# A change to a kernel

A Trainium2 kernel in raw Bass. Each change is traced through the code before it is run; then its result is given, and at the end why.

## The inputs

From the reference program:

~~~python
D_MODEL = 1024
BATCH = 1
SEQ = 1024
DEPTH = 1
GRID_W = 64
CTX_LEN = 256
H_A = 8
KV_A = 2
G_A = H_A // KV_A
DH_A = 64
WINDOW = 128
BLOCK = 128
BAND = BLOCK + 2 * WINDOW
H_B = 8
NOPE_B = 64
ROPE_B = 32
V_B = 64
Q_RANK = 384
KV_RANK = 256
MLA_SCALE = (NOPE_B + ROPE_B) ** -0.5
W_QA = H_A * DH_A
W_KA = KV_A * DH_A
W_VA = KV_A * DH_A
IN_WIDTHS = (W_QA, W_KA, W_VA, Q_RANK, KV_RANK, ROPE_B)
IN_DIM = sum(IN_WIDTHS)
SPLIT_POINTS = tuple(int(v) for v in np.cumsum(IN_WIDTHS)[:-1])
MIX_DIM = H_A * DH_A + H_B * V_B
N_EXPERTS = 16
CAP_FACTOR = 2
D_FF = 512
ROPE_BASE = 10000.0
EPS = 1e-6
CHUNK = 64
GDN_HEADS = 4
GDN_DK = 128
GDN_DV = 128
GDN_CONV = 4
ATT_HEADS = 8
ATT_DH = 64
ATT_BAND = 9
REL_CLIP = 128
D_FF_2 = 2816
FFN_CONV = 3
KEY_A = GDN_HEADS * GDN_DK
VAL_A = GDN_HEADS * GDN_DV
WIDTH_B = ATT_HEADS * ATT_DH
IN_SIZES = (KEY_A, KEY_A, VAL_A, VAL_A, GDN_HEADS, GDN_HEADS,
            WIDTH_B, WIDTH_B, WIDTH_B, D_MODEL, D_MODEL)
D_IN = sum(IN_SIZES)
def setup_inputs(seed=0):
    out = dict(first_inputs(seed))
    for name, value in second_inputs(seed + 1).items():
        if name != "x":
            out[name + "_2"] = value
    return out
def setup_inputs(seed=0):
    import zlib
    import numpy as np
    out = dict(_drawn_inputs(seed))
    spreads = {}
    factors = {'ctx': 2.696,
     'b_mod': 6.66,
     'norm_attn': 8.0,
     'norm_ffn': 6.896,
     'sink': 8.0,
     'q_norm': 8.0,
     'kv_norm': 8.0,
     'w_q_up': 2.856,
     'norm_mix_w_2': 4.714,
     'gdn_norm_w_2': 7.558,
     'norm_ffn_w_2': 13.36,
     'conv_ffn_b_2': 14.256,
     'norm_final_w_2': 7.48,
     'rel_bias_2': 3.419}
    for name, (base, spread) in spreads.items():
        noise = np.random.default_rng([zlib.crc32(name.encode()), seed]).standard_normal(out[name].shape)
        drawn = base * np.exp(spread * noise) if base else spread * noise
        out[name] = __import__('jax').numpy.asarray(drawn.astype(out[name].dtype))
    for name, factor in factors.items():
        out[name] = (out[name] * factor).astype(out[name].dtype)
    return out
~~~

## The kernel

This version passes the check below. Parts that the changes do not touch are left out, as marked.

~~~python
import numpy as np
import concourse.bass as bass
from concourse import mybir
F32 = mybir.dt.float32
BF16 = mybir.dt.bfloat16
U32 = mybir.dt.uint32
I32 = mybir.dt.int32
ALU = mybir.AluOpType
ACT = mybir.ActivationFunctionType
AX = mybir.AxisListType
P = 128
D = 1024
KD = D // P
SEQ, CTX = 1024, 256
NT, NC = SEQ // P, CTX // P
# ... lines 16 to 18 left out
NEG = -1e30
# ... lines 20 to 26 left out
NE, CAP, FF = 16, 128, 512
KF = FF // P
GH, GDK = 4, 128
CHUNK = 64
HS, DS = 8, 64
LEAD = 512
# ... lines 33 to 36 left out
        self.eng, self.sem, self.n = eng, sem, 0
    def put(self, ins):
        ins.then_inc(self.sem, 1)
        self.n += 1
# ... lines 41 to 50 left out
        self.words = (nc.sbuf_usable_end - self.base) // 32 * 8
        self.mine = []
    def sem(self, name):
        self.mine.append(self.nc.alloc_semaphore(name))
        return self.mine[-1]
# ... lines 56 to 61 left out
    def area(self, name, at, *shape, dtype=F32, parts=P):
        n = int(np.prod(shape)) * (2 if dtype == BF16 else 4) // 4
        assert at + n <= self.words, (name, at, n, self.words)
        return self.nc.alloc_sbuf_tensor_at(name, [parts, *shape], dtype, offset=self.base + 4 * at)
    def bank(self, b, n=BANK):
        return self.ps[:, BANK * b:BANK * b + n]
# ... lines 68 to 110 left out
    squared, rooted, inverted, normed, turned, by_act, by_dve = (
        c.sem(f"rows_{s}") for s in ("squared", "rooted", "inverted", "normed", "turned", "by_act", "by_dve"))
# ... lines 113 to 191 left out
def project_in(c, k, d, x, junk, slab, part):
# ... lines 193 to 195 left out
    mm, vec, copied, sq, scaled, sd, rs, link, turn = (c.sem(f"in_{s}") for s in
                                                       ("product", "rotated", "copied", "squares", "scaled", "root", "recip", "banks", "link"))
    squared, rooted, inverted, normed, turned, by_act, by_dve = (
        c.sem(f"late_rows_{s}") for s in ("squared", "rooted", "inverted", "normed", "turned", "by_act", "by_dve"))
# ... lines 200 to 213 left out
    with nc.Block(no_gpsimd_drain=True) as block:
# ... lines 215 to 226 left out
            def turn(slot):
                for i in (2 * slot, 2 * slot + 1):
                    t0, n, q = groups[i]
                    pe.wait_ge(normed, t0 + n - 4)
                    if i >= 2:
                        pe.wait_ge((by_act, by_dve)[i % 2], i // 2)
                    for j in range(n):
                        last = nc.tensor.transpose(bank_of(i)[:, P * j:P * j + P], x[:, t0 - 4 + j, P * q:P * q + P], k.ident[:, :])
                    last.then_inc(turned, 1)
# ... lines 236 to 318 left out
            def turned_out(slot):
                i = 2 * slot + 1
                dve.wait_ge(turned, i + 1)
                scale, shift = factors(i)
                nc.vector.tensor_scalar(target(i), bank_of(i), scale, shift, ALU.mult, ALU.add).then_inc(by_dve, 1)
# ... lines 324 to 354 left out
        def _(act):
# ... lines 356 to 363 left out
            def turned_out(slot):
                i = 2 * slot
                act.wait_ge(turned, i + 1)
                scale, shift = factors(i)
                nc.scalar.activation(target(i), bank_of(i), ACT.Identity, scale=scale, bias=shift).then_inc(by_act, 1)
            squares(4, NT)
            n_sq = 0
            for t in range(NK):
# ... lines 372 to 387 left out
                for a, n, s in parts:
                    if n_sq:
                        act.wait_ge(sq, n_sq)
                    nc.scalar.activation(junk[:, 0:n], raw[:, a:a + n], ACT.Square,
                                         scale=n ** -0.5, accum_out=k.lstat[:, 0, t, s:s + 1]).then_inc(sq, 1)
                    n_sq += 1
                act.wait_ge(sq, n_sq)
                nc.scalar.activation(k.lstat[:, 1, t, 0:len(parts)], k.lstat[:, 0, t, 0:len(parts)], ACT.Sqrt,
                                     bias=k.eps[:, 0:1]).then_inc(sd, 1)
# ... lines 397 to 466 left out
        self.masks, self.sink, self.bias = masks, sink, bias
        self.tiles = len(values[0])
def attend_pairs(c, k, name, pairs, bufs, bias_in=None, before=None):
# ... lines 470 to 485 left out
    def second(u):
        return 2 * BANK if pairs[u].tiles <= 4 else 2 * BANK - P
# ... lines 488 to 511 left out
    with nc.Block(no_gpsimd_drain=True) as block:
# ... lines 513 to 515 left out
        def _(pe):
            def turn(s, part):
                for g in of_pair[s][part]:
                    _, a, m, _, _ = pieces[g]
                    pe.wait_ge(evened, 2 * s + 1 + (a + m - 1) // pairs[s].tiles)
                    if use_of_piece[g] >= 2:
                        pe.wait_ge(*freed[use_of_piece[g] - 2])
                    for j in range(m):
                        last = nc.tensor.transpose(turn_bank(g, P * m)[:, P * j:P * j + P], tile_of(s, a + j), k.ident[:, :])
                    last.then_inc(turned, 1)
# ... lines 526 to 577 left out
        def _(dve):
# ... lines 579 to 586 left out
            for s in range(-2, n + 1):
                u = s + 2
                if u < n:
# ... lines 590 to 597 left out
                    else:
# ... lines 599 to 603 left out
                        for e in range(2):
                            step.put(nc.vector.tensor_tensor_reduce(out=pre[:, u % 2, e, 0:m], in0=scores(u, e, 0, m), in1=pair.bias[e],
                                                                    scale=1.0, scalar=NEG, op0=ALU.add, op1=ALU.max,
                                                                    accum_out=st[:, 0, e:e + 1]))
# ... lines 608 to 628 left out
        def _(act):
            for s in range(-2, n):
# ... lines 631 to 633 left out
                if u < n:
# ... lines 635 to 641 left out
                    for e in range(2):
                        nc.scalar.activation(prob[:, u % 3, e, 0:m], scores(u, e, 0, m) if pre is None else pre[:, u % 2, e, 0:m],
                                             ACT.Exp, bias=st[:, 1, e:e + 1], accum_out=st[:, 2, e:e + 1]).then_inc(exped, 1)
def attend_latent(c, k, name, heads, bufs, before=None):
# ... lines 646 to 664 left out
    def turned_out(eng, u, i):
        if i == 1:
            eng.wait_ge(out_dve, u + 1)
        else:
            eng.wait_ge(out_act, 2 * u + (1 if i == 0 else 2))
# ... lines 670 to 672 left out
    with nc.Block(no_gpsimd_drain=True) as block:
# ... lines 674 to 676 left out
        def _(pe):
            def turn(u, i):
                g = 3 * u + i
                if g >= 2:
                    turned_out(pe, (g - 2) // 3, (g - 2) % 3)
                a, m = PART[i]
                for j in range(m):
                    last = nc.tensor.transpose(turn_bank(u, i)[:, P * j:P * j + P], prob[:, u % 3, P * (a + j):P * (a + j) + P],
                                               k.ident[:, :])
                last.then_inc(turned, 1)
# ... lines 687 to 749 left out
        def _(act):
            for s in range(-2, n):
# ... lines 752 to 757 left out
                if u < n:
# ... lines 759 to 762 left out
                    nc.scalar.activation(prob[:, u % 3, :], scores(u), ACT.Exp, bias=st[:, 0, u % 2:u % 2 + 1],
                                         accum_out=st[:, 1, u % 2:u % 2 + 1]).then_inc(exped, 1)
# ... lines 765 to 767 left out
def first_attention(c, k, d, upto=99):
# ... lines 769 to 775 left out
    k.junk = k.tmp
# ... lines 777 to 779 left out
    k.tile_in = [c.kept_sem(f"tile_in{t}") for t in range(NK)]
# ... lines 781 to 859 left out
def mix_and_route(c, k, d):
    nc = c.nc
    product, gated, summed, squared, rooted, inverted, normed, turned, h_by_act, h_by_dve, logits = (
        c.sem(f"mix_{s}") for s in ("product", "gated", "summed", "squared", "rooted", "inverted", "normed", "turned", "h_by_act", "h_by_dve",
# ... lines 864 to 867 left out
    x1, xn, h2T, junk, stat = k.x1, k.xn, k.h2T, k.junk, k.stat
    aff, affT, vals, idxs, idxf, rev, cols, sel = k.route
    wg, wu, wd = k.expert_w
    rated, rows_out = c.sem("route_rated"), c.sem("route_rows_out")
    slab_in, slab_summed, slab_out, gate_made, gate_out = (c.sem(f"gate_f_{s}") for s in ("slab_in", "summed", "copied", "made", "out"))
# ... lines 873 to 875 left out
    with nc.Block(no_gpsimd_drain=True) as block:
        @block.sync
        def _(sp):
            for t in range(NT):
                sp.dma_start(x1[:, t, :], d["x"][0, P * t:P * t + P, :]).then_inc(k.tile_in[t], 16)
# ... lines 881 to 888 left out
            for t in range(NT):
                sp.wait_ge(normed, t + 1)
                sp.dma_start(k.xn_dram[P * t:P * t + P, :], xn[:, t % 4, :]).then_inc(xn_out[t % 4], 16)
                sp.dma_start(k.y_dram[P * t:P * t + P, :], x1[:, t, :]).then_inc(y_out, 16)
# ... lines 893 to 906 left out
        def _(pe):
# ... lines 908 to 914 left out
            def turn(t):
                pe.wait_ge(normed, t + 1)
                if t:
                    pe.wait_ge(h_by_act, t)
                    pe.wait_ge(h_by_dve, t)
                for q in range(KD):
                    last = nc.tensor.transpose(c.ps[:, 4 * BANK + P * q:4 * BANK + P * q + P], xn[:, t % 4, P * q:P * q + P], k.ident[:, :])
                last.then_inc(turned, 1)
# ... lines 923 to 955 left out
            for i in range(2):
                pe.wait_ge(slab_in, 16 * (i + 1))
                if i == 0:
                    pe.wait_ge(summed, 2 * NT)
# ... lines 960 to 965 left out
            for i, (at, src) in enumerate(((0, vals), (0, idxf), (32, rev[0]), (32, rev[1]))):
                last = nc.tensor.transpose(c.bank(i // 2)[:, NE * (i % 2):NE * (i % 2) + NE], src[at:at + NE, :], k.ident[at:at + NE, at:at + NE])
                last.then_inc(listed, 1)
        @block.scalar
        def _(act):
            def turned_out(t):
                act.wait_ge(turned, t + 1)
                if t >= 2:
                    act.wait_ge(rated, t - 1)
                for q in range(4):
                    last = nc.scalar.activation(h2T[:, t % 2, q, :], c.ps[:, 4 * BANK + P * q:4 * BANK + P * q + P], ACT.Identity,
                                                scale=k.scale_f[:, q:q + 1], bias=k.mod[:, 16 + q, 0:1])
                last.then_inc(h_by_act, 1)
            def exponents(b):
                act.wait_ge(shifted, b + 1)
                a = aff[:, :, 32 * b:32 * b + NE]
                nc.scalar.activation(a, a, ACT.Exp).then_inc(exped, 1)
            def routed_out(t):
                act.wait_ge(rated, t + 1)
# ... lines 985 to 1006 stand in the diff
                act.wait_ge(slab_summed, i + 1)
                nc.scalar.activation(k.gate_part[i][:, :], c.bank(i), ACT.Identity).then_inc(slab_out, 1)
# ... lines 1009 to 1012 left out
        def _(dve):
            step = Chain(dve, link)
            def mixed(half, t):
# ... lines 1016 to 1018 left out
                if half == 0:
                    dve.wait_ge(k.tile_in[t], 16 * 2)
                dve.wait_ge(product, i + 1)
                if i >= 2:
                    dve.wait_ge(summed, i - 1)
                nc.vector.tensor_tensor(tmp, c.bank(i % 4), k.gate_a[:, at], ALU.mult).then_inc(gated, 1)
                dve.wait_ge(gated, i + 1)
                nc.vector.tensor_tensor(x1[:, t, at], tmp, x1[:, t, at], ALU.add).then_inc(summed, 1)
            def turned_out(t):
                dve.wait_ge(turned, t + 1)
                if t >= 2:
                    dve.wait_ge(rated, t - 1)
                for q in range(4, 8):
                    last = nc.vector.tensor_scalar(h2T[:, t % 2, q, :], c.ps[:, 4 * BANK + P * q:4 * BANK + P * q + P], k.scale_f[:, q:q + 1],
                                                   k.mod[:, 16 + q, 0:1], ALU.mult, ALU.add)
                last.then_inc(h_by_dve, 1)
            def normed_tile(t):
                dve.wait_ge(rooted, t + 1)
                nc.vector.reciprocal(stat[:, 2, t:t + 1], stat[:, 1, t:t + 1]).then_inc(inverted, 1)
# ... lines 1038 to 1041 left out
                nc.vector.tensor_scalar(xn[:, t % 4, :], x1[:, t, :], stat[:, 2, t:t + 1], None, ALU.mult).then_inc(normed, 1)
# ... lines 1043 to 1060 left out
            for t in range(NT + 1):
                if t < NT:
                    mixed(1, t)
                if t:
                    turned_out(t - 1)
# ... lines 1066 to 1068 left out
                    soften(0, 0)
                if t == 7:
                    soften(0, 1)
# ... lines 1072 to 1084 stand in the diff
            step(nc.vector.tensor_copy(idxf[0:NE, :], idxs[0:NE, :]))
            dve.sem_inc(ranked, 1)
            dve.wait_ge(listed, 4)
            for b in range(2):
                step.put(nc.vector.tensor_copy(sel[:, b:4:2, :], c.bank(b)[:, 0:2 * NE].rearrange("p (i e) -> p i e", e=NE)))
            step.wait()
            step.put(nc.vector.tensor_tensor(k.valT[:, :], sel[:, 0, :], sel[:, 1, :], ALU.max))
            step.put(nc.vector.tensor_tensor(sel[:, 4, :], sel[:, 0, :], sel[:, 1, :], ALU.is_ge))
# ... lines 1093 to 1095 left out
def experts(c, k, d):
    nc = c.nc
    names = ("x_turned", "hidden", "h_turned", "down", "x_by_act", "x_by_dve", "silu", "gated", "h_out", "y_made", "y_added")
# ... lines 1099 to 1102 left out
    with nc.Block(no_gpsimd_drain=True) as block:
        @block.sync
        def _(sp):
            sp.dma_start(k.norm_rows[:, :], d["norm_final"]).then_inc(k.norm_rows_in, 16)
            for e in range(3, NE):
                sp.wait_ge(s["hidden"], e - 2)
                sp.dma_start(wg[e % 3][:, :, :], d["w_gate"][e]).then_inc(k.wg_in[e % 3], 16)
                sp.dma_start(wu[e % 3][:, :, :], d["w_up"][e]).then_inc(k.wg_in[e % 3], 16)
                sp.wait_ge(s["down"], e - 2)
# ... lines 1112 to 1117 stand in the diff
                nc.gpsimd.indirect_dma_start(out=x[:, e % 4, :], out_offset=None, in_=k.xn_dram,
                                             in_offset=bass.IndirectOffsetOnAxis(ap=k.idxT[:, e:e + 1], axis=0)
# ... lines 1120 to 1122 left out
            for e in range(NE):
                if e + 4 < NE:
# ... lines 1125 to 1127 left out
                if e:
                    pool.wait_ge(s["y_added"], 16 * e)
                nc.gpsimd.indirect_dma_start(out=k.y_dram, out_offset=bass.IndirectOffsetOnAxis(ap=k.idxT[:, e:e + 1], axis=0),
                                             in_=y[e % 2][:, :], in_offset=None, compute_op=ALU.add).then_inc(s["y_added"], 16)
            pool.wait_ge(s["y_added"], 16 * NE)
# ... lines 1133 to 1177 left out
        def _(act):
            def turned(e):
# ... lines 1180 to 1182 left out
                for q in range(4, 8):
                    last = nc.scalar.activation(xT[:, e % 2, q, :], c.ps[:, P * q:P * q + P], ACT.Identity,
                                                scale=k.scale_f[:, q:q + 1], bias=k.mod[:, 16 + q, 0:1])
# ... lines 1186 to 1199 left out
        def _(dve):
# ... lines 1201 to 1208 left out
            def result(e):
                dve.wait_ge(s["down"], e + 1)
                if e >= 2:
                    dve.wait_ge(s["y_added"], 16 * (e - 1))
# ... lines 1213 to 1217 left out
            for e in range(NE):
# ... lines 1219 to 1222 left out
                if e + 1 < NE:
# ... lines 1224 to 1226 left out
            result(NE - 1)
def join_blocks(c, k, d, loads, x, xw, junk, stat, hT, w_z, w_ba, ring, ring_in, ba_rows, z, w_v, T, T3):
    nc = c.nc
# ... lines 1230 to 1235 stand in the diff
    B11, B12, B21, B22 = (hT[:, 4 * a:4 * a + 4, BANK * b:BANK * b + BANK] for a in range(2) for b in range(2))
# ... lines 1237 to 1244 stand in the diff
            sp.dma_start(w_ba[:, :, :], d["w_ba"]).then_inc(k.second_in, 16)
            for i in range(2):
# ... lines 1247 to 1259 left out
            return c.ps[:, (4 + 2 * (t % 2)) * BANK + P * q:(4 + 2 * (t % 2)) * BANK + P * q + P]
        @block.scalar
# ... lines 1262 to 1267 stand in the diff
                nc.scalar.activation(stat[:, 5, t:t + 1], stat[:, 4, t:t + 1], ACT.Sqrt, bias=k.eps[:, 0:1]).then_inc(rooted2, 1)
            def turned_out(t):
                act.wait_ge(turned, t + 1)
# ... lines 1271 to 1293 stand in the diff
                if t == 5:
                    act.wait_ge(ba_made, 1)
                    nc.scalar.activation(ba_rows[:, :, :], c.ps[:, 4 * BANK:6 * BANK].rearrange("p (b n) -> p b n", b=2), ACT.Identity).then_inc(ba_out, 1)
# ... lines 1297 to 1300 left out
        def _(dve):
            def first(t):
                dve.wait_ge(k.tile_in[t], 16 * 3)
                nc.vector.tensor_tensor(xw[:, t, :], x[:, t, :], k.norm_rows[:, :], ALU.mult).then_inc(weighed, 1)
            def second(t):
                dve.wait_ge(rooted, t + 1)
                nc.vector.reciprocal(stat[:, 2, t:t + 1], stat[:, 1, t:t + 1]).then_inc(inverted, 1)
                dve.wait_ge(inverted, t + 1)
                dve.wait_ge(weighed, t + 1)
                nc.vector.tensor_scalar(x[:, t, :], xw[:, t, :], stat[:, 2, t:t + 1], None, ALU.mult).then_inc(scaled, 1)
                dve.wait_ge(weighed_sq, t + 1)
                nc.vector.scalar_tensor_tensor(stat[:, 4, t:t + 1], stat[:, 3, t:t + 1], stat[:, 2, t:t + 1], stat[:, 2, t:t + 1],
                                               ALU.mult, ALU.mult).then_inc(passed, 1)
            def third(t):
                dve.wait_ge(rooted2, t + 1)
                nc.vector.reciprocal(stat[:, 6, t:t + 1], stat[:, 5, t:t + 1]).then_inc(inverted2, 1)
                dve.wait_ge(inverted2, t + 1)
                dve.wait_ge(scaled, t + 1)
                nc.vector.tensor_scalar(xw[:, t, :], x[:, t, :], stat[:, 6, t:t + 1], None, ALU.mult).then_inc(normed, 1)
            def turned_out(t):
                dve.wait_ge(turned, t + 1)
                if t == 0:
                    dve.wait_ge(mix_in, 16)
                for q in range(4, KD):
                    last = nc.vector.tensor_scalar(hT[:, q, P * t:P * t + P], turned_at(t, q), k.norm_mix[:, q:q + 1], None, ALU.mult)
                last.then_inc(by_dve, 1)
# ... lines 1327 to 1341 stand in the diff
            for t in range(NT):
                dve.wait_ge(x_out[t], 16)
            nc.vector.tensor_tensor(T[:, 0, :, :], B12, B11, ALU.subtract).then_inc(rows_summed, 1)
# ... lines 1345 to 1349 left out
            dve.wait_ge(k.second_in, 16 * (len(loads) + 1))
# ... lines 1351 to 1354 left out
        def _(pe):
            def turn(t):
                pe.wait_ge(normed, t + 1)
                if t >= 2:
                    pe.wait_ge(by_act, t - 1)
                    pe.wait_ge(by_dve, t - 1)
                for q in range(KD):
                    last = nc.tensor.transpose(turned_at(t, q), xw[:, t, P * q:P * q + P], k.ident[:, :])
                last.then_inc(turned, 1)
            def gate(t):
                if t == 0:
                    pe.wait_ge(k.w_z_in, 16)
                pe.wait_ge(by_act, t + 1)
                pe.wait_ge(by_dve, t + 1)
# ... lines 1369 to 1383 stand in the diff
                    pe.wait_ge(k.second_in, 16 * (len(loads) + 1))
                    for half in range(2):
# ... lines 1386 to 1396 left out
def first_experts(c, k, d):
    nc, F = c.nc, k.F
    k.x1 = c.area("x1", F + 9216, NT, D)
    k.xn = c.area("xn", F + 17408, 4, D)
    k.h2T = c.area("h2T", F + 21504, 2, KD, P)
    at = F + 23552
    k.route = (c.area("aff", at, 4, 32 + NE), c.area("affT", at + 192, BANK, parts=32 + NE), c.area("top_vals", at + 704, CAP, parts=32 + NE),
               c.area("top_idx", at + 832, CAP, dtype=U32, parts=32 + NE), c.area("top_idx_f", at + 960, CAP, parts=32 + NE),
               [c.area(f"turned_back{i}", at + 1088 + 128 * i, CAP, parts=32 + NE) for i in range(2)], c.area("route_cols", at + 1344, 3, NT),
               c.area("pairs", at + 1368, 6, NE))
    k.w_router, k.rated, k.pick16 = c.area("w_router", at + 1464, KD, 32), c.area("rated_rows", at + 1720, 2, P), c.area("pick16", at + 1976, NE)
    k.junk = c.area("route_junk", k.rope_at, D)
    k.gate_slab, k.gate_part = [c.area(f"gate_slab{i}", F + a, KD, BANK) for i, a in enumerate((1024, 5120))], [c.area("gate_part0", k.silu_rows_at + 392, BANK),
                                                                                                         c.area("gate_part1", k.rope_at + D, BANK)]
    k.valT = c.area("valT", F + 37888, NE)
    k.idxT = c.area("idxT", F + 37904, NE, dtype=U32)
    k.xn_dram = nc.dram_tensor("xn_rows", (SEQ, D), F32).ap()
    k.y_dram = nc.dram_tensor("expert_sums", (SEQ, D), F32).ap()
    k.norm_rows_in = c.kept_sem("norm_rows_in")
    k.wg_in, k.wd_in = [c.sem(f"wg_in{i}") for i in range(3)], [c.sem(f"wd_in{i}") for i in range(3)]
    k.expert_w = ([c.area(f"expert_wg{i}", F + a, KD, FF) for i, a in enumerate((25600, 38832, 5120))],
                  [c.area(f"expert_wu{i}", F + a, KD, FF) for i, a in enumerate((29696, 42928, 9216))],
                  [c.area(f"expert_wd{i}", F + a, KF, D) for i, a in enumerate((33792, 1024, 13312))])
    mix_and_route(c, k, d)
    gate = k.gate_a_at
    k.moe = (c.area("expert_x", F + 17408, 4, D), c.area("expert_xT", F + 21504, 2, KD, P), c.area("expert_silu", gate, FF),
# ... lines 1423 to 1428 stand in the diff
    x["w_router"] = by_rows(np.pad(a["w_router"][0], ((0, 0), (0, 32 - NE))))
    x["pick16"] = (np.arange(P)[:, None] % 32 == np.arange(NE)[None, :]).astype(np.float32)
    for n in ("w_gate", "w_up", "w_down"):
        w = a[n][0]
        x[n] = np.ascontiguousarray(w.reshape(NE, w.shape[1] // P, P, w.shape[2]).transpose(0, 2, 1, 3))
    x["norm_final"] = rows(a["norm_final"])
class Filler:
# ... lines 1436 to 1462 left out
    def copy_out(self, act, key):
        nc = self.c.nc
        while 8 * (self.out + 1) <= self.points[key]:
# ... lines 1466 to 1474 left out
            nc.scalar.activation(to, self.c.bank(6 + half), ACT.Identity, scale=self.k.qb_scale[:, f:f + 1]).then_inc(self.copied, 1)
# ... lines 1476 to 1483 left out
def delta_features(c, k, d, hT, w, w_in, qv, kT, v_tile, acc, u, sq, T, T3, S, part, rows, w_v):
    nc = c.nc
    rows_out, picked = c.sem("feat_rows_out"), c.sem("feat_picked")
    made, w_summed, first_out, corner_out, combined, tapped, conv, ready, squared, summed = (
        c.sem(f"feat_{s}") for s in ("product", "w_summed", "first_out", "corner_out", "combined", "tapped", "convolved", "ready", "squared",
                                     "summed"))
    K, N, H = 4, 6, BANK
# ... lines 1491 to 1520 left out
    with nc.Block(no_gpsimd_drain=True) as block:
# ... lines 1522 to 1527 left out
        def _(pool):
# ... lines 1529 to 1540 left out
            for f in range(N):
                if f < 4:
                    for g in range(2 * f, 2 * f + 2):
                        pool.wait_ge(ready, g + 1)
                        if f:
                            pool.wait_ge(summed, f)
                        nc.gpsimd.tensor_tensor(by_tile(sq[:, g % 2, :]), feature(g), feature(g), ALU.mult).then_inc(squared, 1)
                if f + 2 < N:
                    weight_sums(f + 2)
            pool.wait_ge(squared, 8)
        @block.tensor
        def _(pe):
            for f in range(N):
                pe.wait_ge(w_in[f % 2], 16 * (f // 2 + 1))
                for m in ORDER:
# ... lines 1556 to 1570 left out
                    if m == 5 and 1 <= f < 5:
                        pe.wait_ge(squared, 2 * f)
# ... lines 1573 to 1577 left out
                        last.then_inc(summed, 1)
# ... lines 1579 to 1594 left out
        def _(act):
            for f in range(N):
# ... lines 1597 to 1604 left out
                if 1 <= f < 5:
                    act.wait_ge(summed, f)
# ... lines 1607 to 1610 left out
                for g in range(2):
# ... lines 1612 to 1614 left out
                    nc.scalar.activation(acc[:, g, :], u[:, g, :], ACT.Identity, scale=tap(f, g, 0)).then_inc(tapped, 1)
# ... lines 1616 to 1650 left out
def delta_tokens(c, k, d, hT, w_v, v, qv, kT, v_tile, kd, kbg, vb, rows, fill):
# ... lines 1652 to 1658 left out
    T = NT * GH
# ... lines 1660 to 1663 left out
    with nc.Block(no_gpsimd_drain=True) as block:
# ... lines 1665 to 1673 left out
        def _(pe):
            def turn(t):
                if t >= 2:
                    pe.wait_ge(used, 3 * (t - 1))
                for h in range(GH):
                    nc.tensor.transpose(c.bank(2 + 2 * (t % 2))[:, P * h:P * h + P], kT[:, h, P * t:P * t + P], k.ident[:, :])
                for h in range(GH):
                    i = 2 * P * (NT * h + t) - CHUNK
                    x = flat[:, i:i + P] if i > 0 else v_tile[:, :]
                    last = nc.tensor.transpose(c.bank(3 + 2 * (t % 2))[:, P * h:P * h + P], x, k.ident[:, :])
                last.then_inc(turned, 1)
# ... lines 1685 to 1706 left out
        def _(act):
# ... lines 1708 to 1712 left out
            nc.scalar.activation(G[:, G_LOG:G_LOG + 2, :], G[:, G_MIN:G_MIN + 2, :], ACT.Exp).then_inc(exped, 1)
            act.wait_ge(exped, 1)
            nc.scalar.activation(G[:, G_LOG:G_LOG + 2, :], G[:, G_LOG:G_LOG + 2, :], ACT.Ln, bias=k.ones[:, 0:1]).then_inc(logged, 1)
# ... lines 1716 to 1726 left out
            nc.scalar.activation(k.chunk_decay[:, :, :], k.chunk_decay[:, :, :], ACT.Exp).then_inc(scaled, 1)
# ... lines 1728 to 1770 left out
def delta_inverse(c, k, qv, kT, kbg, vb, PT, w, fill, gates_turned):
# ... lines 1772 to 1778 left out
    def bank(t, b, n=W):
        return c.bank(3 * (t % 2) + b, n)
# ... lines 1781 to 1794 left out
    with nc.Block(no_gpsimd_drain=True) as block:
# ... lines 1796 to 1891 left out
        def _(act):
            for i, pair in enumerate(pairs):
                for t in pair:
# ... lines 1895 to 1898 left out
                    for b, E, done in ((0, EK, exps), (2, EQ, exps_q)):
                        for h in range(GH):
                            last = nc.scalar.activation(E[:, t % 2, C * h:C * h + C], bank(t, b)[:, C * h:C * h + C], ACT.Exp,
                                                        bias=k.gates[:, G_BIAS, GH * t + h:GH * t + h + 1])
# ... lines 1903 to 1941 left out
def delta_scan(c, k, qv, kd, PT, UV, S, Sg, Us, o, tq, z, fill, gates_turned):
    nc = c.nc
    wq, us, ku, st, sg, ot, link = (c.sem(f"scan_{s}") for s in ("wq", "u", "ku", "state", "decayed", "out", "link"))
    N = SEQ // CHUNK
# ... lines 1946 to 2005 left out
def gated_norm(c, k, o, z, tmp, cols, oaT, loads, fill):
    nc = c.nc
    sums, rooted, link, made, turned, out = (c.sem(f"gnorm_{s}") for s in ("sums", "root", "link", "made", "turned", "out"))
    T = NT * GH
# ... lines 2010 to 2057 left out
def mix_branches(c, k, d, hT, aT, bT, big, small, S, T, Ta, Tb, part, pr, sig, w_o, x, slot, xn, norm_row, stat, junk, hT3, ffn_w, WT, copies):
    nc = c.nc
    G, N = 8, 16
# ... lines 2061 to 2065 left out
    squared, rooted, inverted, normed, turned, by_act, by_dve, stored = (
        c.sem(f"x3_{s}") for s in ("squared", "rooted", "inverted", "normed", "turned", "by_act", "by_dve", "stored"))
# ... lines 2068 to 2124 left out
    with nc.Block(no_gpsimd_drain=True) as block:
# ... lines 2126 to 2188 left out
            def turn(n):
                pe.wait_ge(normed, n + 1)
                if n:
                    pe.wait_ge(by_act, n)
                    pe.wait_ge(by_dve, n)
                for q in range(KD):
                    last = nc.tensor.transpose(c.ps[:, 4 * BANK + P * q:4 * BANK + P * q + P], xn[:, n % 4, P * q:P * q + P], k.ident[:, :])
                last.then_inc(turned, 1)
# ... lines 2197 to 2263 left out
            def turned_out(n):
                t = TILES[n]
                act.wait_ge(turned, n + 1)
                nc.scalar.activation(hT3[:, 0:4, P * t:P * t + P], c.bank(4).rearrange("p (q n) -> p q n", q=4), ACT.Identity).then_inc(by_act, 1)
# ... lines 2268 to 2302 left out
        def _(dve):
# ... lines 2304 to 2335 left out
            def turned_out(n):
                t = TILES[n]
                dve.wait_ge(turned, n + 1)
                nc.vector.tensor_copy(hT3[:, 4:8, P * t:P * t + P], c.bank(5).rearrange("p (q n) -> p q n", q=4)).then_inc(by_dve, 1)
# ... lines 2340 to 2421 left out
def ffn_up(c, k, d, hT, raw, L1, L2, X2, act, acc, u, corners, T, part, chain, down):
# ... lines 2423 to 2476 left out
    with nc.Block(no_gpsimd_drain=True) as block:
# ... lines 2478 to 2610 left out
        def _(act_eng):
# ... lines 2612 to 2618 left out
            def tap(p, fi, g):
# ... lines 2620 to 2626 left out
                nc.scalar.activation(acc[:, fi, g, :], u[:, g, fi, :], ACT.Identity, scale=k.ffn_taps[:, (f * 2 + g) * 4 + 2:(f * 2 + g) * 4 + 3],
                                     bias=k.ffn_taps[:, (f * 2 + g) * 4 + 3:(f * 2 + g) * 4 + 4]).then_inc(tapped, 1)
# ... lines 2629 to 2762 left out
def ffn_down(c, k, d, act_rows, last_rows, w, sums, x, stat, junk, out):
    nc = c.nc
    RING, N, H, READY, SUMMED, ENDING = 8, NF2 // 2, BANK, 4, 6, 4
    w_in = k.down_in
    used, a_summed, b_summed, made, added, squared, meaned, rooted, inverted, scaled, stored = (
        c.sem(f"down_{s}") for s in ("used", "a_summed", "b_summed", "product", "added", "squared", "mean", "root", "inverse", "scaled",
# ... lines 2769 to 2772 left out
    PRODUCTS = (((A11,), None, (B12, B22), ALU.subtract, ((0, 1, ALU.add), (1, 1, ALU.add))),
# ... lines 2774 to 2781 left out
    for s in range(STEPS):
        left, _, right, _, _ = PRODUCTS[s // N]
# ... lines 2784 to 2796 left out
    with nc.Block(no_gpsimd_drain=True) as block:
        @block.sync
        def _(sp):
            for f in range(2 * N - 2, 2 * N):
                sp.dma_start(k.act_dram[f], last_rows[f % 2]).then_inc(rows_out, 16)
            for s in range(RING, STEPS):
# ... lines 2803 to 2805 left out
                if s == RING + 3:
# ... lines 2807 to 2809 left out
                    for t in range(NT):
                        sp.dma_start(x[:, t, :], k.x_dram[P * t:P * t + P, :]).then_inc(k.tile_in[t], 16)
# ... lines 2812 to 2830 left out
        def _(pe):
            def stationary_of(s):
                left, _, _, _, _ = PRODUCTS[s // N]
                return sums[:, (a_count[s] - 1) % 4, :] if len(left) == 2 else left[0](s % N)
            def operands(s):
                left, _, right, _, _ = PRODUCTS[s // N]
# ... lines 2837 to 2869 left out
        def _(dve):
# ... lines 2871 to 2875 left out
            def add(p, t):
                if p == 0:
                    for a in (0, 1):
                        dve.wait_ge(k.tile_in[4 * a + t], 16 * k.turn_down)
# ... lines 2880 to 2885 left out
            def mean(t):
                dve.wait_ge(squared, {0: 2 * t + 2, 1: 8 + 4 + t % 4 + 1}[t // 4])
                nc.vector.tensor_tensor(stat[:, 2, t:t + 1], stat[:, 0, t:t + 1], stat[:, 1, t:t + 1], ALU.add).then_inc(meaned, 1)
            def scale(t):
                dve.wait_ge(rooted, t + 1)
                nc.vector.reciprocal(stat[:, 4, t:t + 1], stat[:, 3, t:t + 1]).then_inc(inverted, 1)
# ... lines 2892 to 2911 left out
        def _(act):
            def square(t, b):
                nc.scalar.activation(junk[:, :], x[:, t, H * b:H * b + H], ACT.Square, scale=D ** -0.5,
                                     accum_out=stat[:, b, t:t + 1]).then_inc(squared, 1)
            def root(t):
                act.wait_ge(meaned, t + 1)
                nc.scalar.activation(stat[:, 3, t:t + 1], stat[:, 2, t:t + 1], ACT.Sqrt, bias=k.eps[:, 0:1]).then_inc(rooted, 1)
            for t in range(4):
                act.wait_ge(added, added_upto(4, t))
                for b in range(2):
                    if t or b:
                        act.wait_ge(squared, 2 * t + b)
                    square(t, b)
                root(t)
            for t in range(4, 8):
                act.wait_ge(added, added_upto(5, t - 4))
                act.wait_ge(squared, 8 + t - 4)
                square(t, 0)
            for t in range(4, 8):
                act.wait_ge(added, added_upto(6, t - 4))
                act.wait_ge(squared, 12 + t - 4)
                square(t, 1)
                root(t)
def second_block(c, k, d, out):
    nc = c.nc
    at = [k.F2]
    def put(name, *shape, dtype=F32):
        n = int(np.prod(shape)) * (2 if dtype == BF16 else 4) // 4
        t = c.area("s_" + name, at[0], *shape, dtype=dtype)
        at[0] += -(-n // 8) * 8
        return t
    loads = []
# ... lines 2944 to 2951 left out
    k.norm_mix = put("norm_mix", KD)
    k.conv_taps, k.ffn_taps = loaded("conv_taps", 12 * 4), loaded("ffn_taps", 2 * NF2 * 4)
    k.dt_bias, k.a_log, k.gdn_norm, k.qb_scale = loaded("dt_bias", GH), loaded("a_log", GH), loaded("gdn_norm", GDK), loaded("qb_scale", 8)
    k.ones, k.eps_q, k.a_exp = put("ones", P), put("eps_q", 1), put("a_exp", GH)
    k.gates, k.chunk_decay = put("gates", 16, NT * GH), put("chunk_decay", 2, NT * GH)
    k.ba, k.cols = put("ba", NT, 2 * GH), put("cols", 2, NT * GH)
    k.second_in, k.n_second = c.sem("second_in"), len(loads)
    A = at[0]
    assert A <= k.F
    k.x_dram = nc.dram_tensor("x_rows", (SEQ, D), F32).ap()
# ... lines 2962 to 2966 left out
    M = A + 8192
    g4 = lambda t: list(range(t, t + 4))
    top = c.words - NT * D
    assert M == k.F + 5680
    ring = [c.area(f"feat_ring{i}", M + 12288 + 2048 * i, 2 * KD, P) for i in range(2)]
    ring_in = [c.sem(f"feat_ring_in{i}") for i in range(2)]
# ... lines 2973 to 2979 stand in the diff
    v_tile = c.area("v_first", M + 39936, P)
    delta_features(c, k, d, hT, ring, ring_in, qv, kT, v_tile, c.area("feat_acc", M + 20480, 2, SEQ), c.area("feat_u", M + 22528, 2, SEQ),
# ... lines 2982 to 3003 left out
    bias = c.area("band_bias", M + 16384, HS, 5 * P)
# ... lines 3005 to 3017 left out
    for i in range(HS // 2):
        for qt in range(NT):
# ... lines 3020 to 3026 left out
            pairs.append(Pair([qkT[64 * e:64 * e + 64, i, P * qt:P * qt + P] for e in range(2)], [(e, a, key[e][:, a:b]) for e, a, b in cuts],
                              [[v[:, t, 64 * (2 * i + e):64 * (2 * i + e) + 64] for t in range(lo, qt + 1)] for e in range(2)],
                              obT[:, i, P * qt:P * qt + P],
                              bias=[bias[:, 2 * i + e, P * (5 - n):5 * P] for e in range(2)]))
# ... lines 3031 to 3074 left out
def layout_second(x, a):
# ... lines 3076 to 3097 left out
    bias = a["rel_bias"][0][:, np.clip(LEAD + r - j, -128, 128) + 128]
# ... lines 3099 to 3111 left out
def constants(c, k, d):
    at = [0]
    def put(name, *shape, dtype=F32, parts=P):
        n = int(np.prod(shape)) * (2 if dtype == BF16 else 4) // 4
        t = c.area(name, at[0], *shape, dtype=dtype, parts=parts)
        at[0] += -(-n // 8) * 8
        return t
    k.constants, k.late_constants = [], []
    k.eps, k.stat, k.tmp = put("eps", 1), put("stat", 3, NK), put("tmp", D)
# ... lines 3121 to 3226 left out
~~~

## The check

Each version is built for the chip and then run in the instruction-level simulator with its race detector on. The run must end, and the outputs must be finite and agree with the reference within bounds. A version can fail by a data race, a semaphore race, a deadlock, NaN or inf, wrong values, a read of memory that it has not written, or a refusal by the build. The simulator fills memory that was never written with NaN and refuses most reads of bytes that still belong to an earlier tile.

## Change 1, to the kernel above

~~~diff
--- before.py
+++ after.py
@@ -985,22 +985,24 @@
                 if t >= 2:
                     act.wait_ge(logits, t - 1)
                 nc.scalar.activation(k.rated[:, t % 2, :], rated_rows(t), ACT.Identity).then_inc(rows_out, 1)
+            def roots(t):
+                act.wait_ge(summed, NT + t + 1)
+                if t:
+                    act.wait_ge(squared, t)
+                nc.scalar.activation(junk[:, :], x1[:, t, :], ACT.Square, scale=D ** -0.5, accum_out=stat[:, 0, t:t + 1]).then_inc(squared, 1)
+                act.wait_ge(squared, t + 1)
+                nc.scalar.activation(stat[:, 1, t:t + 1], stat[:, 0, t:t + 1], ACT.Sqrt, bias=k.eps[:, 0:1]).then_inc(rooted, 1)
             for t in range(NT + 1):
+                if t == NT - 1:
+                    roots(t)
                 if t:
                     turned_out(t - 1)
                 if t >= 2:
                     routed_out(t - 2)
-                if t < NT:
-                    act.wait_ge(summed, NT + t + 1)
-                    if t:
-                        act.wait_ge(squared, t)
-                    nc.scalar.activation(junk[:, :], x1[:, t, :], ACT.Square, scale=D ** -0.5, accum_out=stat[:, 0, t:t + 1]).then_inc(squared, 1)
-                    act.wait_ge(squared, t + 1)
-                    nc.scalar.activation(stat[:, 1, t:t + 1], stat[:, 0, t:t + 1], ACT.Sqrt, bias=k.eps[:, 0:1]).then_inc(rooted, 1)
-                if t == 6:
+                if t < NT - 1:
+                    roots(t)
+                if t == NT - 1:
                     exponents(0)
-                if t == 7:
-                    nc.scalar.activation(cols[:, 2, 0:1], k.eps[:, 0:1], ACT.Exp)
             routed_out(NT - 1)
             exponents(1)
             for i in range(2):
@@ -1072,13 +1074,12 @@
             soften(1, 0)
             soften(1, 1)
             dve.wait_ge(lists, 1)
-            step(nc.vector.tensor_copy(affT[:, :], c.bank(6)[0:32 + NE, :]))
             for r in range(NR):
-                top = vals[:, 8 * r:8 * r + 8]
-                step(nc.vector.max(top, affT[:, :]))
-                step.put(nc.vector.max_index(idxs[:, 8 * r:8 * r + 8], top, affT[:, :]))
+                top, left = vals[:, 8 * r:8 * r + 8], affT[:, :] if r else c.bank(6)[0:32 + NE, :]
+                step(nc.vector.max(top, left))
+                step.put(nc.vector.max_index(idxs[:, 8 * r:8 * r + 8], top, left))
                 if r < NR - 1:
-                    step(nc.vector.match_replace(affT[:, :], top, affT[:, :], -1.0))
+                    step(nc.vector.match_replace(affT[:, :], top, left, -1.0))
             step.wait()
             step.put(nc.vector.tensor_copy(rev[0][32:32 + NE, :], vals[32:32 + NE, ::-1]))
             step.put(nc.vector.tensor_copy(rev[1][32:32 + NE, :], idxs[32:32 + NE, ::-1]))
@@ -1112,6 +1113,9 @@
                 sp.dma_start(wd[e % 3][:, :, :], d["w_down"][e]).then_inc(k.wd_in[e % 3], 16)
             sp.wait_ge(s["hidden"], NE - 1)
             sp.dma_start(k.w_z[:, :, :], d["w_z"]).then_inc(k.w_z_in, 16)
+            sp.wait_ge(s["y_added"], 16 * NE)
+            for t in range(NT):
+                sp.dma_start(k.x2[:, t, :], k.y_dram[P * t:P * t + P, :]).then_inc(k.tile_in[t], 16)
         @block.gpsimd
         def _(pool):
             def gather(e):
@@ -1230,6 +1234,7 @@
     squared, weighed, weighed_sq, rooted, inverted, scaled, passed, rooted2, inverted2, normed, turned, by_act, by_dve = (
         c.sem(f"join_{s}") for s in ("squared", "weighed", "weighed_squared", "rooted", "inverted", "scaled", "passed", "rooted2", "inverted2",
                                      "normed", "turned", "by_act", "by_dve"))
+    warmed = c.sem("join_warmed")
     x_out, mix_in = [c.sem(f"x2_out{i}") for i in range(NT)], c.sem("norm_mix_in")
     rows_summed, ba_made, ba_out, ba_picked = c.sem("z_rows_summed"), c.sem("ba_made"), c.sem("ba_out"), c.sem("ba_picked")
     product, copied, gated, stored = (c.sem(f"z_{s}") for s in ("product", "copied", "weighed", "stored"))
@@ -1237,8 +1242,6 @@
     with nc.Block(no_gpsimd_drain=True) as block:
         @block.sync
         def _(sp):
-            for t in range(NT):
-                sp.dma_start(x[:, t, :], k.y_dram[P * t:P * t + P, :]).then_inc(k.tile_in[t], 16)
             sp.dma_start(k.norm_mix[:, :], d["norm_mix"]).then_inc(mix_in, 16)
             for dst, src in loads:
                 sp.dma_start(dst, src).then_inc(k.second_in, 16)
@@ -1262,6 +1265,8 @@
         def _(act):
             def roots(t):
                 act.wait_ge(squared, t + 1)
+                if t == 0:
+                    act.wait_ge(warmed, 1)
                 nc.scalar.activation(stat[:, 1, t:t + 1], stat[:, 0, t:t + 1], ACT.Sqrt, bias=k.eps[:, 0:1]).then_inc(rooted, 1)
             def roots2(t):
                 act.wait_ge(passed, t + 1)
@@ -1271,23 +1276,25 @@
                 for q in range(4):
                     last = nc.scalar.activation(hT[:, q, P * t:P * t + P], turned_at(t, q), ACT.Identity, scale=k.norm_mix[:, q:q + 1])
                 last.then_inc(by_act, 1)
-            for t in range(NT + 3):
+            nc.scalar.activation(stat[:, 1, 0:1], k.eps[:, 0:1], ACT.Sqrt).then_inc(warmed, 1)
+            for t in range(NT + 1):
+                if t:
+                    roots2(t - 1)
                 if t < NT:
                     act.wait_ge(k.tile_in[t], 16 * 3)
                     if t:
                         act.wait_ge(squared, t)
                     nc.scalar.activation(junk[:, 0, :], x[:, t, :], ACT.Square, scale=D ** -0.5, accum_out=stat[:, 0, t:t + 1]).then_inc(squared, 1)
                     roots(t)
+                if t:
+                    if t == 1:
+                        act.wait_ge(mix_in, 16)
+                    turned_out(t - 1)
+                if t < NT:
                     act.wait_ge(weighed, t + 1)
                     if t:
                         act.wait_ge(weighed_sq, t)
                     nc.scalar.activation(junk[:, 1, :], xw[:, t, :], ACT.Square, scale=D ** -0.5, accum_out=stat[:, 3, t:t + 1]).then_inc(weighed_sq, 1)
-                if 1 <= t < NT + 1:
-                    roots2(t - 1)
-                if t >= 3:
-                    if t == 3:
-                        act.wait_ge(mix_in, 16)
-                    turned_out(t - 3)
             for t in range(NT):
                 act.wait_ge(product, t + 1)
                 nc.scalar.activation(z[:, t], c.bank(t % 4).rearrange("p (h n) -> p h n", h=GH), ACT.Silu).then_inc(copied, 1)
@@ -1327,15 +1334,14 @@
             nc.vector.memset(k.ones[:, :], 1.0)
             nc.vector.memset(k.eps_q[:, :], EPS * GDK)
             dve.wait_ge(k.norm_rows_in, 16)
-            for t in range(NT + 3):
+            for t in range(NT + 1):
+                if t:
+                    second(t - 1)
+                    third(t - 1)
                 if t < NT:
                     first(t)
-                if 1 <= t < NT + 1:
-                    second(t - 1)
-                if 2 <= t < NT + 2:
-                    third(t - 2)
-                if t >= 3:
-                    turned_out(t - 3)
+                if t:
+                    turned_out(t - 1)
             dve.wait_ge(by_act, NT)
             dve.wait_ge(by_dve, NT)
             dve.wait_ge(weighed_sq, NT)
@@ -1369,15 +1375,17 @@
                 if t >= 4:
                     pe.wait_ge(copied, t - 3)
                 for q in range(KD):
+                    if q == KD // 2:
+                        for u in inside.get(t, ()):
+                            turn(u)
                     last = nc.tensor.matmul(c.bank(t % 4), hT[:, q, P * t:P * t + P], w_z[:, q, :], start=q == 0, stop=q == KD - 1)
                 last.then_inc(product, 1)
+            inside, behind = {0: (1,), 1: (3,), 2: (5,), 3: (7,)}, {0: (2,), 1: (4,), 2: (6,)}
             turn(0)
-            turn(1)
             for t in range(NT):
                 gate(t)
-                if t < 3:
-                    turn(2 * t + 2)
-                    turn(2 * t + 3)
+                for u in behind.get(t, ()):
+                    turn(u)
                 if t == 5:
                     pe.wait_ge(by_act, NT)
                     pe.wait_ge(by_dve, NT)
@@ -1423,6 +1431,7 @@
              c.area("expert_h", gate + 512, FF), c.area("expert_hT", k.silu_rows_at, KF, P),
              [c.area("expert_y0", F + 23552, D), c.area("expert_y1", F + 24576, D)])
     k.norm_rows = k.tmp
+    k.x2 = c.area("x2", c.words - NT * D, NT, D)
     k.w_z, k.w_z_in = c.area("w_z", F + 5680, KD, 512), c.kept_sem("w_z_in")
     experts(c, k, d)
 def layout_experts(x, a):
@@ -2973,7 +2982,7 @@
     w_ba = c.area("w_ba", M + 22592, KD, 32)
     w_v = c.area("w_v", M + 28736, KD, 512)
     T, T3 = c.area("feat_rows", M + 32832, 3, 4, BANK), c.area("feat_rows3", M + 16384, 4, BANK)
-    join_blocks(c, k, d, loads, c.area("x2", top, NT, D), c.area("x2_weighed", top - NT * D, NT, D),
+    join_blocks(c, k, d, loads, k.x2, c.area("x2_weighed", top - NT * D, NT, D),
                 c.area("junk2", M + 16384, 2, D), c.area("join_stat", M + 18432, 7, NT), hT, k.w_z, w_ba, ring, ring_in,
                 c.area("ba_rows", M + 22848, 2, BANK), c.area("z_rows", M + 4096, NT, GH, GDK), w_v, T, T3)
     qv, kT = c.area("q_and_v", M, GH, NT, 4, CHUNK), c.area("kT", M + 8192, GH, SEQ)
~~~

### Trace

1. The hunks in order:
   - `mix_and_route`, scalar: `roots(t)` is factored out. At t = 7 it precedes `turned_out(6)` and `routed_out(5)`. `exponents(0)` moves from t = 6 to t = 7, and a dummy Exp into `cols[:, 2, 0:1]` goes.
   - `mix_and_route`, vector: the copy of bank 6 into `affT` goes, so round 0 reads PSUM.
   - `experts`, sync: waits `y_added` at 256, then eight loads of `y_dram` into `k.x2`, on `tile_in`.
   - `join_blocks`: new `warmed`, and the loads are removed. The scalar and vector loops shrink to NT + 1 trips.
   - `join_blocks`, tensor: turns 1, 3, 5, 7 go inside the gate groups, and turns 2, 4, 6 behind them.
   - "x2" is allocated in `first_experts` and passed as `k.x2`.

2. Can roots(7) on the scalar queue block on itself? It waits `summed` ≥ 16, the second-half add of tile 7 by `mixed(1, 7)`. The vector queue issues `mixed(1, 7)` before its own `turned_out(6)`, so in the passing code this product could not depend on `h_by_dve` ≥ 7. `turn(7)` waits `h_by_act` and `h_by_dve` at 7 together, so that path is not ahead of the product. Another postponed signal is `rows_out` = 6 from `routed_out(5)`. Whether tensor work waiting for it precedes product 15 lies in lines left out; no printed line shows such an order. `squared` ≥ 7 is met by roots(6). `stat` columns are per tile, and `junk` reuse is held by `squared` ≥ t.

3. Does the later `exponents(0)` stall `soften(0, 1)`? Before it, besides the waits of roots(7), the queue needs `turned` ≥ 7, `rated` ≥ 6, `logits` ≥ 4 and `shifted` ≥ 1. `turned` 7 needs normed tile 6, issued before vector trip 7. `rated` 6 needs `h_by_dve` 6, from vector trip 6. The `soften(0, 0)` call precedes the `t == 7` one in the loop. None needs anything after `soften(0, 1)`, so no cycle appears on the printed lines. The removed Exp wrote one element of `cols` with exp(eps), a value of no use to routing; no printed line reads it.

4. Round 0 operands: `max(top, bank 6)` has one PSUM input. `max_index(idxs, top, bank 6)` and `match_replace(affT, top, bank 6, -1.0)` have `top` in SBUF and one tensor in PSUM. The Trainium skill's PSUM page allows VectorE at most one PSUM tensor input and exempts the inputs of these match pairs. Outputs are SBUF. Shapes agree: [48, 512] in, `affT` [48, 512] out. Is `affT` written before round 1 reads it? `match_replace` in round 0 writes all of it, and the step call holds the next `max`. The argument is built before the call, so the call must put and then wait; `top` is therefore complete before `max_index`.

5. Could another engine touch bank 6 during the longer read? `lists` ≥ 1 covers its writer. Later tensor writes include the gate slabs into `c.bank(i)`, banks 0 and 1, and the list transposes into banks 0 and 1. The scalar engine reads banks 0 and 1 there. `routed_out(7)` precedes `exponents(1)`, whose result the lists need. No collision on the printed lines.

6. The early loads: source `y_dram`. The pool waits `y_added` ≥ 16e before each scatter, so value 256 means all sixteen landed. No other increment of that semaphore is printed, so the wait is met in only one way. The added `sp.wait_ge` follows `hidden` ≥ 15, which has no dependence on sync after the last weight loads.

7. Destination: `c.words - 8192`. The highest printed expert buffer is `expert_wu1`, F + 42928 .. F + 47024, which must fit in `words`. `expert_wg1` starts at F + 38832, exactly 8192 below that end, so x2 may lie on the slot-1 weights. Who reads these last? Expert 13 (13 % 3 = 1). Its matmuls precede expert 15's down product on the in-order tensor queue; then comes the vector's y, then the scatter, then `y_added` 256, then sync. `idxT` at F + 37904 and `valT` are also finished by then: the last scatter has completed and the last y has been made. `w_z` at F + 5680 .. 9776 is far below. The overlap closes at the wait for 256.

8. `tile_in` is a `kept_sem`, so it survives the block. It receives 16 in the first stage, 32 after `mix_and_route` (which waits 32), and 48 here; the join waits 48. Each tile has its own semaphore. The offset is the same as `top`, and the old allocation of the name is replaced by `k.x2`, so there is no duplicate.

9. `warmed`: Sqrt of `k.eps` into `stat[:, 1, 0:1]`. The region was an expert's y buffer (F + 24112), and those scatters are complete. The rewrite by roots(0) waits `warmed` ≥ 1, and the vector reads it only after `rooted` ≥ 1.

10. Join, scalar against vector.
    - Trip 0: scalar squares x0, gives `rooted` 1, waits `weighed` 1 from first(0), gives `weighed_sq` 1.
    - Trip 1: vector second(0) has its `rooted`, `weighed` and `weighed_sq` at 1 and gives `passed` 1. Scalar roots2(0) gives `rooted2` 1, and third(0) gives `normed` 1. Vector first(1) comes before its turned_out(0). Scalar then squares x1, drains turn(0), and finds `weighed` 2.
    - Trip 4: vector second(3) needs `weighed_sq` 4, from the end of scalar trip 3, which needs turn(2).
    - Trip 8: second(7), third(7), roots2(7), turned_out(7) finish.

    Is xw overwritten while squared? second(t) waits `weighed_sq` ≥ t + 1 before third(t). x[t] is rewritten after `rooted` ≥ t + 1, itself after the square. `junk` reuse keeps both waits.

11. Tensor queue: turn(0); gate(0) waits `by_act` and `by_dve` 1; at q = 4, turn(1) waits `normed` 2. That needs `weighed_sq` 2 and `rooted2` 2, behind only turn(0). Then turn(2) waits `normed` 3 and `by_act` 1; `normed` 3 needs scalar trip 2's turned_out(1), served by turn(1). gate(1) waits 2, and turn(3) waits `by_act` 2. turn(4) waits 3 and `normed` 5, where trip 4 drains turn(3), already issued. gate(2) holds turn(5), waiting 4; turn(6) waits 5; gate(3) holds turn(7), waiting 6 and `normed` 8. The order is 0 to 7, all served. `copied` is first needed by gate(4), after the last turn, so the scalar loop can end.

12. Does a turn inside an open group spoil it? Gates use banks 0 to 3; turns use banks 4, 5 or 6, 7. The skill's PSUM page confines a cleared zero region to the written bank, so gate sums survive. Turn(t) waits for drain t - 2 of its banks. `inside` is bound before the first `gate` call. Bank 4 and 5 reuse by the ba product still waits `by_act` and `by_dve` NT.

13. After the vector loop, `by_act`, `by_dve` and `weighed_sq` at NT plus the `x_out` waits still guard `T` over x2. `mix_in` is waited before scalar turned_out(0) and vector turned_out(0), and its DMA is first on sync.

14. Every examined suspicion closes. The riskiest new access is the x2 load over expert buffers, closed by `sp.wait_ge(s["y_added"], 16 * NE)`. A residual doubt rests on the unprinted tensor order around product 15 and `rows_out`. The forecast is a pass.

Verdict before the run: it passes the check (chance of passing: 88 in 100).

### Result

The version passed the check. It also gave the right result on a Trainium2 chip.

## Why change 1 passed

A near version deadlocked:

~~~text
DeadlockException: Deadlock detected!
simulate(): machine quiescent with 37 timeline(s) still parked — deadlock:
  core 0 I-10102: parked on SemWait { wait: SyncWait { sync_type: semaphore, id: 129, ant_name: Some("join_turned"), wait_mode: sem_ge_imm, wait_value: Some(8), wait_reg: None }, receive_overhead_ns: 7 }
  core 0 I-10259: parked on SemWait { wait: SyncWait { sync_type: semaphore, id: 147, ant_name: Some("z_copied"), wait_mode: sem_ge_imm, wait_value: Some(1), wait_reg: None }, receive_overhead_ns: 29 }
[cut]
~~~

From that version to this one:

~~~diff
--- before.py
+++ after.py
@@ -1381,5 +1381,5 @@
                     last = nc.tensor.matmul(c.bank(t % 4), hT[:, q, P * t:P * t + P], w_z[:, q, :], start=q == 0, stop=q == KD - 1)
                 last.then_inc(product, 1)
-            inside, behind = {0: (1,), 1: (2,), 2: (3,), 3: (5,), 4: (7,)}, {2: (4,), 3: (6,)}
+            inside, behind = {0: (1,), 1: (3,), 2: (5,), 3: (7,)}, {0: (2,), 1: (4,), 2: (6,)}
             turn(0)
             for t in range(NT):
~~~

The tightest place is the tensor queue in `join_blocks`. `gate(t)` from t = 4 waits, before its first matmul, for `copied` ≥ t - 3, which is 1 at t = 4. `copied` is incremented only by the scalar Silu loop, which follows all nine trips of the scalar loop. The ninth trip runs `turned_out(7)`, which waits `turned` ≥ 8. So all eight turns must be issued before `gate(4)` waits. The line `inside, behind = {0: (1,), 1: (3,), 2: (5,), 3: (7,)}, {0: (2,), 1: (4,), 2: (6,)}` puts turn(7) inside gate(3), where no `copied` wait exists.

The near version has `4: (7,)`. There gate(4) stops at `copied` ≥ 1 before it reaches its own q = 4, where turn(7) stands. The scalar queue stops at `turned` ≥ 8, before its first Silu. The message shows both ends: `join_turned` at 8 and `z_copied` at 1. Each waits for work queued behind the other. The rule comes from the code's waits and each engine's program order.

The other turns also fit the new loops: turn(u) needs `normed` ≥ u + 1, which depends on the drain of turn(u - 1). Those turns are issued in order 0 to 7.

The trace in hindsight. The forecast was right. Step 11 decided it: it recounted the turn order and closed with "`copied` is first needed by gate(4), after the last turn", exactly the point where the near version stops. Step 2 left the unprinted tensor order around product 15 and `rows_out` open, and step 3 relied on an unprinted call for normed tile 6. Step 4 inferred the chain call's put and wait from its use. The run and the chip result settle that no hang or wrong result came from these. Step 7's overlap recounts: F + 47024 less 8192 is F + 38832.

To carry over. When work is moved inside a loop body of an in-order queue, check each wait at the head of that body: its increment must not sit behind a consumer of the moved work on the other engine.
